# A change to a kernel

A Trainium2 kernel in Tile. Each change is traced through the code before it is run; then its result is given, and at the end why.

## The inputs

From the reference program:

~~~python
D_MODEL = 1024
BATCH = 1
SEQ = 256
DEPTH = 2
D_MIX = D_MODEL
W_GROUP = D_MIX // 4
HEAD_DIM = 64
ROT_DIM = HEAD_DIM // 4
ROPE_THETA = 500000.0
Q_BLOCK = 128
EPS = 1e-6
DSA_HEADS = W_GROUP // HEAD_DIM
IDX_HEADS = 8
IDX_DIM = 32
IDX_ROT = IDX_DIM // 4
DSA_TOPK = 256
NSA_HEADS = W_GROUP // HEAD_DIM
CMP_LEN = 32
CMP_STRIDE = 16
SLC_BLOCK = 64
SLC_TOPN = 16
WINDOW = 512
CONV_WIDTH = 3
POOL_GROUPS = 4
POOL_WINDOWS = (2, 4, 8, 16)
POOL_CH = W_GROUP // POOL_GROUPS
D_IN = sum(w for _, w in IN_SPLITS)
take_rows = jax.vmap(lambda a, i: a[i])
GRID_W = 64
CTX_LEN = 256
D_FF = 2816
GLA_HEADS = 4
GLA_DK = 64
GLA_DV = 128
GLA_QK = GLA_HEADS * GLA_DK
GLA_V = GLA_HEADS * GLA_DV
GLA_RANK = 16
GLA_TAU = 16.0
GLA_CHUNK = 64
MLA_HEADS = 4
MLA_D_NOPE = 128
MLA_D_ROPE = 64
MLA_D_V = 128
MLA_D_CQ = 384
MLA_D_CKV = 128
MLA_SCALE = (MLA_D_NOPE + MLA_D_ROPE) ** -0.5
NA_HEADS = 16
NA_HEAD_DIM = 64
NA_KH = 8
NA_KW = 16
ROPE_BASE = 10000.0
N_EVEN = (DEPTH + 1) // 2
def setup_inputs(seed=0):
    out = dict(first_inputs(seed))
    for name, value in second_inputs(seed + 1).items():
        if name != "x":
            out[name + "_2"] = value
    return out
def setup_inputs(seed=0):
    import zlib
    import numpy as np
    out = dict(_drawn_inputs(seed))
    spreads = {}
    factors = {'pe_cmp': 8.0,
     'gla_wg2_b_2': 2.948,
     'gla_norm_g_2': 8.0,
     'mla_q_norm_g_2': 8.0,
     'mla_kv_norm_g_2': 8.0,
     'na_rpb_2': 5.028}
    for name, (base, spread) in spreads.items():
        noise = np.random.default_rng([zlib.crc32(name.encode()), seed]).standard_normal(out[name].shape)
        drawn = base * np.exp(spread * noise) if base else spread * noise
        out[name] = __import__('jax').numpy.asarray(drawn.astype(out[name].dtype))
    for name, factor in factors.items():
        out[name] = (out[name] * factor).astype(out[name].dtype)
    return out
~~~

## The kernel

This version passes the check below. Parts that the changes do not touch are left out, as marked.

~~~python
import math
from contextlib import ExitStack
import numpy as np
import concourse.bass as bass
import concourse.tile as tile
from concourse import mybir
from concourse.masks import make_identity
from concourse._compat import with_exitstack
F32 = mybir.dt.float32
F32R = mybir.dt.float32r
BF16 = mybir.dt.bfloat16
I32 = mybir.dt.int32
U8 = mybir.dt.uint8
AF = mybir.ActivationFunctionType
OP = mybir.AluOpType
AX = mybir.AxisListType
PSUM = bass.MemoryType.PSUM
P = 128
D = 1024
KD = 8
# ... lines 21 to 43 left out
def _xs(w, n=512):
    K, N = w.shape
    return w.reshape(K // P, P, N // n, n).transpose(1, 2, 0, 3).reshape(P, -1)
def _ws(w):
    K, N = w.shape
    return w.reshape(K // P, P, N // P, P).transpose(1, 2, 0, 3).reshape(P, -1)
def _cols(v):
    return v.reshape(-1, P).T
def _tables():
    f = np.float32
# ... lines 54 to 60 left out
    def put(name, a):
        b = np.zeros((P, a.shape[1]), f)
# ... lines 63 to 65 left out
    for name, half in (("r16", 8), ("r8", 4)):
        c, s = rot(t, 500000.0, half)
        cc = np.concatenate([c, c], 1)
        ss = np.concatenate([-s, s], 1)
        put(name + "c", cc.reshape(2, P, -1).transpose(1, 0, 2).reshape(P, -1))
        put(name + "s", ss.reshape(2, P, -1).transpose(1, 0, 2).reshape(P, -1))
# ... lines 72 to 78 left out
    put("axc", np.concatenate([c, c], 1).reshape(2, P, -1).transpose(1, 0, 2).reshape(P, -1))
    put("axs", np.concatenate([-s, s], 1).reshape(2, P, -1).transpose(1, 0, 2).reshape(P, -1))
    ic = np.zeros((P, 2, 256), f)
    for ct in range(2):
        for g in range(2):
            win = (2, 4, 8, 16)[2 * ct + g]
            ic[64 * g:64 * g + 64, ct] = f(1) / np.minimum(t + 1, win).astype(f)
    put("icnt", ic.reshape(P, -1))
    q = np.arange(P)
    tri = np.where(q[None, :] <= q[:, None], f(0), f(NEG))
    put("tri", tri)
    cm = np.zeros((P, 2, 16), f)
    for m in range(2):
        cm[:, m, :] = np.where((np.arange(16) * 16 + 31)[None, :] <= (q + 128 * m)[:, None], f(0), f(NEG))
    cm[:, :, 15] = NEG
    put("cmask", cm.reshape(P, -1))
    sel = np.zeros((P, 4), f)
    for g in range(0, P, 32):
        for w in range(2):
            sel[g + w, w] = 1
            sel[g + w, 2 + w] = 0.25
    put("sel", sel)
    tab = np.ascontiguousarray(np.concatenate(out, 1))
    lm = np.zeros((P, 7, P), f)
    for n, sft in enumerate((32, 16, 8, 4, 2, 1, 64)):
        lm[:, n] = ((q[:, None] // (2 * sft) == q[None, :] // (2 * sft)) & (q[:, None] // sft != q[None, :] // sft))
    return tab, names, lm.reshape(P, -1)
def pack(i):
    a = {}
    f = {k: np.asarray(v) for k, v in i.items()}
    a["x"] = f["x"].reshape(256, D)
    a["ctx"] = f["ctx_2"].reshape(256, D)
    a["w1"] = np.stack([np.concatenate(
        [np.concatenate([f["w_in"][l][:, _OFF[n][0]:sum(_OFF[n])] for n in g], 1).reshape(KD, P, -1).transpose(1, 0, 2).reshape(P, -1)
         for g in XS1] + [_ws(f["w_in"][l][:, _OFF[n][0]:sum(_OFF[n])]) for n in WS1], 1) for l in range(2)])
    a["w1o"] = np.stack([_xs(f["w_out"][l]) for l in range(2)])
    a["cmp"] = np.stack([np.concatenate([f[n][l].reshape(16, P, 64).transpose(1, 0, 2).reshape(P, -1)
                                         for n in ("w_cmp_k", "w_cmp_v")], 1) for l in range(2)])
    a["poolw"] = f["pool_w"]
    a["ada"] = np.stack([_xs(f["ada_w_2"][l]) for l in range(2)])
    a["adab"] = f["ada_b_2"]
    a["adabc"] = np.stack([_cols(f["ada_b_2"][l]) for l in range(2)], 1)
    for n in (1, 2):
        wi = f[f"ffn{n}_w_in_2"]
        a[f"f{n}i"] = np.stack([wi[l].reshape(KD, P, 2, NFT, P).transpose(1, 3, 2, 0, 4).reshape(P, -1) for l in range(2)])
        wo = f[f"ffn{n}_w_out_2"]
        a[f"f{n}o"] = np.stack([wo[l].reshape(NFT, P, 2, 512).transpose(1, 2, 0, 3).reshape(P, -1) for l in range(2)])
    ev = f["even_w_in_2"][0]
    c = {n: ev[:, o:o + w] for n, (o, w) in _EOFF.items()}
    pm = np.concatenate([np.arange(0, 64, 2), np.arange(1, 64, 2)])
    cat = np.concatenate([c["ckv"], c["kr"][:, pm], c["cq"]], 1)
    a["ev"] = np.concatenate([_ws(c["q"]), _ws(c["k"]),
                              np.concatenate([c["lf"], c["lb"]], 1).reshape(KD, P, 32).transpose(1, 0, 2).reshape(P, -1),
                              _xs(c["v"]), _ws(c["r"]), _xs(cat, 288)], 1)
    uq = f["mla_w_uq_2"][0].reshape(384, 4, 192)
    nope = np.ascontiguousarray(uq[:, :, :128]).reshape(384, 512)
    rp = np.ascontiguousarray(uq[:, :, 128:][:, :, pm]).reshape(384, 256)
    a["uq"] = np.concatenate([_ws(nope), _xs(rp, 256)], 1)
    ukv = f["mla_w_ukv_2"][0].reshape(128, 4, 256)
    a["ukv"] = np.concatenate([ukv[:, :, :128].reshape(128, 512), ukv[:, :, 128:].reshape(128, 512)], 1)
    a["evo"] = _xs(f["even_w_out_2"][0])
    wg = np.zeros((32, 512), np.float32)
# ... lines 141 to 147 left out
    bias = np.full((64, 16, 7, 64), NEG, np.float32)
# ... lines 149 to 151 left out
    a["bias"] = bias.reshape(64, -1)
    cv = [_cols(f["norm_w"][l]) for l in range(2)]
    cv += [np.stack([_cols(f["conv_w"][l, j]) for j in range(3)], 2).reshape(P, 6) for l in range(2)]
    cv += [_cols(f["pool_scale"][l]) for l in range(2)]
    cv += [np.concatenate([f["pe_cmp"][l].reshape(16, 2, 64).transpose(1, 2, 0).reshape(P, 16)]) for l in range(2)]
    cv += [_cols(f["gla_bg_f_2"][0]), _cols(f["gla_bg_b_2"][0]), _cols(f["gla_norm_g_2"][0]),
           _cols(f["mla_q_norm_g_2"][0]), _cols(f["mla_kv_norm_g_2"][0])]
    cv += [np.stack([_cols(f["c_2"][0]), _cols(f["c_ctx_2"])], 2).reshape(P, 16)]
    a["cols"] = np.concatenate(cv, 1)
    a["fnw"] = f["final_norm_w"].reshape(1, D)
    tab, _, lm = _tables()
    a["tab"] = tab
    a["lmask"] = lm
    return {k: np.ascontiguousarray(v) for k, v in a.items()}
FB1 = ((0, 3), 1.0, 0.5)
FF1 = (0.5, 0.5)
# ... lines 168 to 173 stand in the diff
NCOLS = 89
class Kern:
    def __init__(self, ctx, tc, A, out, stage=None):
        self.ctx, self.tc, self.nc, self.A, self.out = ctx, tc, tc.nc, A, out
        self.stage = stage
        nc = self.nc
        self.cp = ctx.enter_context(tc.tile_pool(name="cp", bufs=1))
        self.wp = ctx.enter_context(tc.tile_pool(name="wp", bufs=3))
        self.sp = ctx.enter_context(tc.tile_pool(name="sp", bufs=4))
        self.dp = ctx.enter_context(tc.tile_pool(name="dp", bufs=1, space=bass.MemoryType.DRAM))
        cp = self.cp
        _, self.tn, _ = _tables()
        self.nm = 0
        ntab = sum(w for _, w in self.tn.values())
# ... lines 188 to 197 left out
        self.trib = cp.tile([P, P], BF16, name="trib")
        nc.vector.tensor_copy(self.trib, self.T("tri"))
        self.XTH = cp.tile([P, KD, 512], F32R, name="XTH")
        self.XTL = cp.tile([P, KD, 512], F32R, name="XTL")
        self.mod, self.grow = [], []
        for l in range(2):
            self.mod.append(cp.tile([P, 9, KD, 2], F32, name=f"mod{l}"))
# ... lines 205 to 211 stand in the diff
        self.X = [self.tl(pool, [P, D], f"X{m}") for m in range(2)]
        self.C = [self.tl(pool, [P, D], f"C{m}") for m in range(2)]
    def T(self, name):
        o, w = self.tn[name]
        return self.tab[:, o:o + w]
    def bank(self, tag):
        self.nm += 1
# ... lines 219 to 223 left out
    def fill(self, n):
        self.frac += n
        n = int(self.frac + 1e-9)
        self.frac -= n
        while n > 0 and self.gens:
            try:
                next(self.gens[0])
                n -= 1
            except StopIteration:
                self.gens.pop(0)
    def settle(self):
        while self.mid:
            self.fill(1)
    def need(self, l, c):
        while (l, c) not in self.done:
            self.fill(1)
    def small(self, shape, tag, dt=F32, bufs=None):
        self.nm += 1
        return self.sp.tile(shape, dt, tag=tag, name=f"{tag}{self.nm}", bufs=bufs)
    def act(self, out, in_, func=AF.Copy, **kw):
        self.nc.scalar.activation(out, in_, func, **kw)
    def copy_any(self, out, in_):
        self.alt ^= 1
        if self.alt:
            self.nc.scalar.activation(out, in_, AF.Copy)
# ... lines 249 to 267 stand in the diff
        pool, tag, bufs = ring or (self.wp, "wr", 4)
        raw = pool.tile([P, 1024], F32, tag=tag, name=f"wr{self.nm}", bufs=bufs)
        self.nc.sync.dma_start(raw[:, :w], src[:, off:off + w])
        return raw
    def wload(self, src, off, w):
        nc = self.nc
        raw = self.wraw(src, off, w)
# ... lines 275 to 281 stand in the diff
            eng = nc.gpsimd
        eng.tensor_sub(lo[:, :w], raw[:, :w], h[:, :w].bitcast(F32))
        return h, lo
    def mm3(self, out, lh, ll, rh, rl, start, stop):
        nc = self.nc
        nc.tensor.matmul(out, lh, rh, start=start, stop=False)
        nc.tensor.matmul(out, lh, rl, start=False, stop=False)
        nc.tensor.matmul(out, ll, rh, start=False, stop=stop)
# ... lines 290 to 292 left out
    def stack_q(self, QA, QB, p, scale=1.0):
# ... lines 294 to 300 left out
        else:
            nc.vector.scalar_tensor_tensor(QA[b], p[a], scale, QA[a].bitcast(F32), op0=OP.mult, op1=OP.subtract)
            nc.vector.scalar_tensor_tensor(QB[a], p[b], scale, QB[b].bitcast(F32), op0=OP.mult, op1=OP.subtract)
    def stack_k(self, H, L, p, scale=1.0):
# ... lines 305 to 307 left out
        for r in (slice(0, 64), slice(64, P)):
            if scale == 1.0:
                nc.vector.tensor_sub(L[r], p, H[r].bitcast(F32))
            else:
                nc.vector.scalar_tensor_tensor(L[r], p, scale, H[r].bitcast(F32), op0=OP.mult, op1=OP.subtract)
# ... lines 313 to 315 left out
    def xs_steps(self, outs, src, off, n, ntok0, mt, K=8, xh=None, xl=None, k0=0, tag="A"):
        xh = self.XTH if xh is None else xh
        xl = self.XTL if xl is None else xl
        outs += [self.bank(tag) for _ in range(mt)]
        kk = 1024 // n
        for u in range(0, K, kk):
# ... lines 322 to 329 left out
            yield
    def xs(self, *a, **kw):
        outs = []
        for _ in self.xs_steps(outs, *a, **kw):
            pass
        return outs
    def ws(self, out, h, lo, ts, K=8, xh=None, xl=None, k0=0, n=P):
        xh = self.XTH if xh is None else xh
        xl = self.XTL if xl is None else xl
# ... lines 339 to 352 left out
    def xt_scaled(self, rows, g, t0):
        nc = self.nc
        def ev(k, p):
# ... lines 356 to 358 left out
            nc.vector.scalar_tensor_tensor(lo, p, g[:, k:k + 1], h.bitcast(F32), op0=OP.mult, op1=OP.subtract)
        self.tr_rows(rows, ev)
    def xt_mod(self, l, ch, who):
# ... lines 362 to 364 left out
        mod = self.mod[l]
        rows, t0 = (self.X, self.C)[who], 256 * who
        def ev(k, p):
# ... lines 368 to 371 left out
            tmp = self.small([P, 256], "modt", bufs=3)
            nc.vector.tensor_scalar(tmp, p, sc, sh, op0=OP.mult, op1=OP.add)
# ... lines 374 to 376 left out
    def gate_rows(self, l, j, who, pool):
        self.need(l, 3 * j + 2)
        self.nm += 1
        gb = pool.tile([P, D], F32, tag="gb", name=f"gb{self.nm}", bufs=self.gbn)
        self.nc.gpsimd.dma_start(gb, self.grow[l][j][who:who + 1].to_broadcast([P, D]))
        return gb
    def accum(self, z, n, p, gb, first):
        nc = self.nc
        cs = slice(n * 512, (n + 1) * 512)
        self.nm += 1
        t = self.accp.tile([P, 512], F32, tag="acc", name=f"acc{self.nm}", bufs=2)
        nc.vector.tensor_mul(t, p, gb[:, cs])
        if first:
            nc.vector.scalar_tensor_tensor(z[:, cs], z[:, cs], ALPHA, t, op0=OP.mult, op1=OP.add)
        else:
            nc.vector.tensor_add(z[:, cs], z[:, cs], t)
    def layernorm(self, rows):
        nc = self.nc
        n = len(rows)
        mv = self.small([P, 4, 2], "lnmv")
        for m, z in enumerate(rows):
            st = self.small([P, 2, 6], "lnst")
# ... lines 399 to 401 left out
        v = self.small([P, 4], "lnv")
        nc.vector.tensor_scalar_add(v[:, :n], mv[:, :n, 1], EPS)
        y = self.rsqrt(v[:, :n], n)
        for m, z in enumerate(rows):
            nc.vector.tensor_scalar(z, z, mv[:, m, 0:1], y[:, m:m + 1], op0=OP.subtract, op1=OP.mult)
    def sumsq(self, dst, src, w):
        junk = self.small([P, D], "junk", BF16, bufs=1)
        self.act(junk[:, :w], src, AF.Square, accum_out=dst)
    def ada(self, l, chunks):
        nc = self.nc
        src = self.A["ada"][l]
        bcol = self.adabc[:, l]
        for c in chunks:
            for n in range(2):
                cs = slice(n * 512, (n + 1) * 512)
                gate = c % 3 == 2
                if gate:
                    bg = self.small([2, 512], "bg", bufs=1)
                    nc.gpsimd.dma_start(bg, self.A["adab"][l:l + 1, c * D + n * 512:c * D + (n + 1) * 512].to_broadcast([2, 512]))
                self.mid = True
                p = self.bank(self.adat)
                for u in range(4):
                    raw = self.wraw(src, (2 * c + n) * 4096 + u * 1024, 1024, self.ring)
                    for j in range(2):
                        g = 64 * (u % 2) + 32 * j
                        nc.tensor.matmul(p[g:g + 32], self.cs[:, 2 * u + j], raw[:, j * 512:(j + 1) * 512], start=u < 2,
                                         stop=u > 1, tile_position=(0, g))
                    if u == 1:
                        yield
                md = self.small([P, 512], "md", bufs=1)
                self.act(md, p)
                yield
                pt = self.bank(self.adat)
                sel = self.T("sel")
                if gate:
                    gr = md[:2]
                    f = 0.25 if c != 5 else 1.0
                    nc.tensor.matmul(pt[:2, :], sel[:, 2:4] if c != 5 else sel[:, 0:2], md, start=True, stop=True)
                    nc.vector.scalar_tensor_tensor(gr, bg, f, pt[:2, :], op0=OP.mult, op1=OP.add)
                    nc.gpsimd.dma_start(self.grow[l][c // 3][:, cs], gr)
                else:
                    for k in range(4):
                        nc.tensor.matmul(pt[:, 2 * k:2 * k + 2], md[:, k * P:(k + 1) * P], sel[:, 0:2], start=True, stop=True)
                    o = self.mod[l][:, c, 4 * n:4 * n + 4]
                    b = bcol[:, 8 * c + 4 * n:8 * c + 4 * n + 4, None].to_broadcast([P, 4, 2])
                    nc.vector.scalar_tensor_tensor(o, pt[:, :8].rearrange("p (k w) -> p k w", w=2), 1.0 if c % 3 == 1 else 0.0, b,
                                                   op0=OP.add, op1=OP.add)
                self.mid = False
                if n:
                    self.done.add((l, c))
                yield
    def ada_in(self):
        nc = self.nc
        c = self.cols[:, C_CC:C_CC + 16]
        t = self.small([P, 16], "adt", bufs=1)
        self.act(t, c, AF.Tanh, scale=0.5)
        s = self.small([P, 16], "ads", bufs=1)
        nc.vector.scalar_tensor_tensor(s, t, 1.0, c, op0=OP.add, op1=OP.mult)
        self.cs = self.cp.tile([P, KD, 32], F32, name="cs")
        nc.vector.memset(self.cs, 0.0)
        nc.vector.tensor_scalar_mul(self.cs[:, :, 0:2], s.rearrange("p (k w) -> p k w", w=2), 0.5)
        self.adabc = self.cp.tile([P, 2, 72], F32, name="adabc")
        nc.scalar.dma_start(self.adabc, self.A["adabc"])
    def ffn_in(self, wi, ft, hid, ts, hs, pool, tag):
# ... lines 466 to 478 left out
        nc.vector.scalar_tensor_tensor(t, t, 1.0, pgu[0], op0=OP.add, op1=OP.mult)
        nc.vector.tensor_mul(t, t, pgu[1])
        self.split(hid[:, 0, hs], hid[:, 1, hs], t)
    def ffn_out(self, wo, n, f0, f1, hid, tiles, tag):
        outs = [self.bank(tag) for _ in tiles]
        for u in range(f0, f1, 2):
# ... lines 485 to 492 left out
            yield
        for (z, gb, c0), o in zip(tiles, outs):
            self.accum(z, n, o, gb, f0 == 0)
    def ffn_one(self, name, l, who, pool, G):
        rows = (self.X, self.C)[who]
# ... lines 498 to 500 left out
        for f0 in range(0, NFT, G):
            f1 = min(f0 + G, NFT)
            hid = []
            for ft in range(f0, f1):
# ... lines 505 to 507 left out
                yield
            for n in range(2):
                yield from self.ffn_out(wo, n, f0, f1, hid, [(z, gb, m * P) for m, z in enumerate(rows)], "A")
        self.layernorm(rows)
    def ffn_two(self, name, l, pool, order, after, fills=(0, 0)):
# ... lines 513 to 515 left out
        for f0 in range(0, NFT, G):
# ... lines 517 to 529 left out
            def tiles(w):
                if w not in gbs:
                    gbs[w] = self.gate_rows(l, 0 if name == "f1" else 2, w, pool)
                return [((self.X, self.C)[w][m], gbs[w], 256 * w + m * P) for m in range(2)]
            if f1 < NFT:
                for n in range(2):
                    for _ in self.ffn_out(wo, n, f0, f1, hid, tiles(order[0]) + tiles(order[1]), "A"):
                        self.fill(fills[1])
            else:
                if fills is FF2:
                    self.fill(1000)
                for w in order:
                    for n in range(2):
                        for _ in self.ffn_out(wo, n, f0, f1, hid, tiles(w), "A"):
                            pass
                    self.layernorm((self.X, self.C)[w])
                    after(w)
    def mixer_out(self, src, l, who, pool):
        gb = self.gate_rows(l, 1, who, pool)
        rows = (self.X, self.C)[who]
# ... lines 550 to 554 left out
    def rope(self, v, cos, sin, half, tag):
        nc = self.nc
        p, m, nh, _ = v.shape
        r = 2 * half
        self.nm += 1
        t1 = self.tp.tile([P, m, nh, r], F32, tag=tag + "1", name=f"{tag}1_{self.nm}", bufs=1)[:p]
        t2 = self.tp.tile([P, m, nh, r], F32, tag=tag + "2", name=f"{tag}2_{self.nm}", bufs=1)[:p]
        cb = cos[:, :, None, :].to_broadcast([p, m, nh, r])
        for j in range(m):
            cb = cos[:, j, None, :].to_broadcast([p, nh, r])
            s1 = sin[:, j, None, 0:half].to_broadcast([p, nh, half])
            s2 = sin[:, j, None, half:r].to_broadcast([p, nh, half])
# ... lines 567 to 570 left out
    def softmax(self, src, Pt, G, scale, ssum, clamp=False):
        nc = self.nc
        mx = self.small([P, 16], "smx")
        nc.vector.tensor_reduce(mx[:, :G], src, axis=AX.X, op=OP.max)
        if clamp:
            nc.vector.tensor_scalar(mx[:, :G], mx[:, :G], -1.0e20, -scale, op0=OP.max, op1=OP.mult)
# ... lines 577 to 580 left out
    def silu2(self, out, p, shape):
# ... lines 582 to 584 left out
        self.nc.vector.scalar_tensor_tensor(out, t, 1.0, p, op0=OP.add, op1=OP.mult)
    def layer1(self, l, b1):
        nc, A, X = self.nc, self.A, self.X
        src = A["w1"][l]
        ss = self.small([P, 2], "ss")
        for m in range(2):
            self.sumsq(ss[:, m:m + 1], X[m], D)
        nc.vector.tensor_scalar(ss, ss, 1.0 / D, EPS, op0=OP.mult, op1=OP.add)
        y = self.rsqrt(ss, 2)
        xn = []
        for m in range(2):
            r = b1.tile([P, D], F32, tag="t4", name=f"xn{l}{m}", bufs=5)
            nc.vector.tensor_scalar_mul(r, X[m], y[:, m:m + 1])
            xn.append(r)
        self.fill(FB1[0][l])
# ... lines 600 to 615 left out
        wi = self.small([P, 2, 8], "wi")
        nc.vector.tensor_scalar_mul(wi, R0[:, :, 480:488], 1.0 / 16.0)
        gt = self.small([P, 2, 12], "gt")
        self.act(gt, R0[:, :, 488:500], AF.Tanh, scale=0.5)
        nc.vector.tensor_scalar(gt, gt, 0.5, 0.5, op0=OP.mult, op1=OP.add)
        qiT = b1.tile([P, 2, 256], F32, tag="qiT", name=f"qiT{l}")
        kd = b1.tile([P, 2, 4, P], F32, tag="t4", name=f"kd{l}", bufs=5)
        for m in range(2):
            nc.vector.tensor_copy(kd[:, m, 0].rearrange("p (r w) -> p r w", w=32),
                                  R0[:, m, None, 256:288].to_broadcast([P, 4, 32]))
            for j in range(3):
                nc.vector.tensor_copy(kd[:, m, 1 + j].rearrange("p (r w) -> p r w", w=64),
                                      R0[:, m, None, 288 + 64 * j:352 + 64 * j].to_broadcast([P, 2, 64]))
# ... lines 629 to 653 left out
        for kv in range(2):
# ... lines 655 to 658 left out
            for m in range(2):
                nc.vector.tensor_copy(dd[:, m].rearrange("p (r w) -> p r w", w=64),
                                      R2[:, m, None, 64 * kv:64 * kv + 64].to_broadcast([P, 2, 64]))
                nc.tensor.transpose(pt[:, m * P:(m + 1) * P], dd[:, m], self.ident)
            blk = b1.tile([P, 16, 15], F32, tag="blk", name=f"blk{l}{kv}", bufs=2)
            for par in range(2):
                ps = slice(64 * par, 64 * par + 64)
                for half in range(2):
                    o = par + 16 * half
                    v = pt[ps, 16 * half:16 * half + 240].rearrange("p (n a b) -> p b a n", n=15, b=2)[:, par]
                    nc.vector.tensor_add(blk[ps, 8 * half:8 * half + 8, :], v,
                                         pe[ps, 8 * half:8 * half + 8, None].to_broadcast([64, 8, 15]))
# ... lines 671 to 676 left out
        nc.vector.tensor_copy(kcd[:15].rearrange("p (r w) -> p r w", w=64), KV[:15, None, 0, :].to_broadcast([15, 2, 64]))
        pt = self.pB()
# ... lines 679 to 681 left out
        zz = self.small([P, 16], "zz", bufs=1)
# ... lines 683 to 687 left out
        for m in range(2):
# ... lines 689 to 691 left out
            for h0 in range(4):
# ... lines 693 to 699 left out
                for j in range(2):
# ... lines 701 to 704 left out
                    else:
                        nc.vector.scalar_tensor_tensor(work, s, wi[:, m, h:h + 1], work, op0=OP.mult, op1=OP.add)
            nc.vector.scalar_tensor_tensor(work[:, nk - P:nk], self.T("tri"), 3.0e8, work[:, nk - P:nk],
                                           op0=OP.mult, op1=OP.add)
            mx8 = self.small([P, 8], "mx8")
# ... lines 710 to 712 left out
            nc.vector.tensor_scalar(work, work, -3.2e38, NEG, op0=OP.is_gt, op1=OP.mult)
            Pt = [b1.tile([P, 4, 256], F32, tag="t4", name=f"P{l}{m}{j}", bufs=5)[:, :, :nk] for j in range(3)]
            ssum = self.small([P, 16], "ssum")
            qs = slice(m * P, (m + 1) * P)
            for h0 in (0, 2):
# ... lines 718 to 723 left out
                nc.vector.tensor_add(v, v, work[:, None, :].to_broadcast([P, 2, nk]))
                self.softmax(v, Pt[0][:, h0:h0 + 2], 2, 0.125, ssum[:, h0:h0 + 2])
            for h in range(4):
# ... lines 727 to 729 left out
                nc.tensor.matmul(v[:, :, nk - P:], self.identb, self.trib[:, None, :].to_broadcast([P, 2, P]), start=False,
                                 stop=True)
                self.softmax(v, Pt[1 + h // 2][:, 2 * (h % 2):2 * (h % 2) + 2], 2, 0.125, ssum[:, 4 + 2 * h:6 + 2 * h])
            sc = self.small([P, 4, 15], "sc", bufs=2)
# ... lines 734 to 738 left out
            nc.vector.tensor_add(sc, pv[:, :, :15], cm[:, m, None, :15].to_broadcast([P, 4, 15]))
            pcm = self.small([P, 4, 15], "pcm", bufs=2)
            self.softmax(sc, pcm, 4, 0.125, ssum[:, 12:16], clamp=True)
            nc.vector.tensor_scalar_max(ssum[:, 12:16], ssum[:, 12:16], 1e-30)
            cf = self.small([P, 16], "cf")
# ... lines 744 to 780 left out
            nc.vector.tensor_mul(ov[:, 0:4], v0[:, 0:4], cf[:, 0:4, None].to_broadcast([P, 4, 64]))
            nc.vector.tensor_mul(t2v, v0[:, 4:8], cf[:, 12:16, None].to_broadcast([P, 4, 64]))
            nc.vector.tensor_mul(tv, O[1].rearrange("p (h d) -> p h d", d=64), cf[:, 4:12, None].to_broadcast([P, 8, 64]))
# ... lines 784 to 789 left out
        def wtile():
            h, lo = self.wload(src, off + wsi[0] * 1024, 1024)
            wsi[0] += 1
            p = self.bank("F")[:, :256]
            self.ws(p, h, lo, slice(0, 256))
            self.fill(FB1[1])
            return p
        sg = b1.tile([P, 4, 256], F32, tag="sg", name=f"sg{l}")
        for j in range(4):
            self.silu2(sg[:, j], wtile(), [P, 256])
        def gated(k, p):
            tmp = self.small([P, 256], "modt", bufs=3)
# ... lines 802 to 806 left out
        for j in range(2):
            self.act(u[:, j], wtile())
        for j in range(2):
            nc.vector.tensor_mul(u[:, j], u[:, j], wtile())
            w = self.cols[:, C_CONV + 6 * l + 3 * j:C_CONV + 6 * l + 3 * j + 3]
            nc.vector.tensor_scalar_mul(yv[:, j], u[:, j], w[:, 2:3])
            for d in (1, 2):
                nc.vector.scalar_tensor_tensor(yv[:, j, d:], u[:, j, :256 - d], w[:, 2 - d:3 - d], yv[:, j, d:],
                                               op0=OP.mult, op1=OP.add)
        for j in range(2):
            nc.vector.tensor_mul(yv[:, j], yv[:, j], wtile())
        for j in range(2):
            self.nm += 1
            s2 = b1.tile([P, 256], F32, tag="s2", name=f"s2_{self.nm}", bufs=2)
            self.silu2(s2, wtile(), [P, 256])
# ... lines 822 to 829 left out
        for j in range(2):
            du = b1.tile([P, 256], F32, tag="k1", name=f"du{l}{j}", bufs=4)
            self.act(du, wtile())
# ... lines 833 to 858 left out
        for j, yd in enumerate(yds):
            self.nm += 1
            s2 = b1.tile([P, 256], F32, tag="s2", name=f"s2_{self.nm}", bufs=2)
            self.silu2(s2, wtile(), [P, 256])
# ... lines 863 to 867 left out
        for n in range(2):
            outs = []
            for _ in self.xs_steps(outs, A["w1o"][l], n * 4096, 512, 0, 2, xh=self.MTH, xl=self.MTL):
                self.fill(FB1[2])
            for m in range(2):
                cs = slice(n * 512, (n + 1) * 512)
                nc.vector.scalar_tensor_tensor(X[m][:, cs], outs[m], 0.5, X[m][:, cs], op0=OP.mult, op1=OP.add)
    def final1(self, b1):
        nc, X = self.nc, self.X
        fw = b1.tile([P, D], F32, tag="t4", name="fw", bufs=5)
        nc.scalar.dma_start(fw, self.A["fnw"].to_broadcast([P, D]))
        ss = self.small([P, 2], "ss")
        for m in range(2):
            self.sumsq(ss[:, m:m + 1], X[m], D)
        nc.vector.tensor_scalar(ss, ss, 1.0 / D, EPS, op0=OP.mult, op1=OP.add)
        y = self.rsqrt(ss, 2)
        for m in range(2):
            nc.vector.scalar_tensor_tensor(X[m], X[m], y[:, m:m + 1], fw, op0=OP.mult, op1=OP.mult)
    def tl(self, pool, shape, tag, bufs=1, dt=F32):
        self.nm += 1
        return pool.tile(shape, dt, tag=tag, name=f"{tag}_{self.nm}", bufs=bufs)
    def even_gates(self, pools, pr, wtile, w0):
        nc, A, tl = self.nc, self.A, self.tl
# ... lines 891 to 898 left out
        lr = tl(pr, [32, 512], "lr")
        self.act(lr, p[:32])
        wg = tl(pr, [32, 512], "wg")
        nc.scalar.dma_start(wg, A["wg2"])
        msk = tl(pr, [P, 512], "smask")
        nc.gpsimd.memset(msk, 1.0)
        nc.gpsimd.memset(msk.rearrange("p (c t) -> p c t", t=64)[:, :, 0:1], 0.0)
        def put(i, j, scale):
            p = wtile()
# ... lines 908 to 911 left out
        bg = self.cols[:, C_BG:C_BG + 4]
        for d in range(2):
            G = tl(pr, [P, 2, 512], "G")
            az = tl(pr, [P, 2, 512], "az")
            for j in range(2):
                p = self.pB()
                nc.tensor.matmul(p, wg[:, d * 256 + j * P:d * 256 + (j + 1) * P], lr, start=True, stop=True)
                b = bg[:, 2 * d + j:2 * d + j + 1]
                pv = p.rearrange("p (s t) -> p s t", s=2)
                self.act(az[:, :, j * 256:(j + 1) * 256], pv, AF.Abs, bias=b)
                nc.vector.tensor_scalar(G[:, :, j * 256:(j + 1) * 256], pv, b, 0.0, op0=OP.add, op1=OP.min)
# ... lines 923 to 927 left out
            for st in range(2):
                B = self.FB[st][:, d * 512:(d + 1) * 512]
                nc.vector.tensor_tensor_scan(B, msk, G[:, st], 0.0, op0=OP.mult, op1=OP.add)
# ... lines 931 to 941 left out
    def even_rest(self, g, pr, wtile):
        nc, tl, src = self.nc, self.tl, self.A["ev"]
        outs = []
        yield from self.xs_steps(outs, src, 4096 + 256, 512, 0, 4)
        for m in range(4):
            self.act(self.V[m], outs[m])
        self.left = 1
        self.R = [tl(pr, [P, 576], "mr", 4) for m in range(4)]
        for c in range(2):
            outs = []
            yield from self.xs_steps(outs, src, 12288 + 256 + c * 8 * 288, 288, 0, 4)
            for m in range(4):
                self.act(self.R[m][:, c * 288:(c + 1) * 288], outs[m][:, :288])
        ps = []
        for j in range(4):
            ps.append(wtile())
            yield
        for j, p in enumerate(ps):
            t = tl(pr, [P, 512], "sil", 2)
            self.act(t, p, AF.Tanh, scale=0.5)
            nc.vector.scalar_tensor_tensor(self.sr[:, j], t, 1.0, p, op0=OP.add, op1=OP.mult)
        self.left = 0
    def gla_stream(self, st, g, fills):
# ... lines 965 to 987 left out
        def base():
            for par, p in enumerate(scores(kq[:, 0], kq[:, 1], diag)):
                nc.vector.tensor_mul(AD[:, par], p.rearrange("p (a n) -> p a n", a=4),
                                     self.ident[:, None, :].to_broadcast([P, 4, P]))
        def level(s):
# ... lines 993 to 997 left out
            if s < 64:
                c1 = FB[:, 0:1026].rearrange("p (a w) -> p a w", w=513)[:, :, s - 1:512:2 * s]
                nc.vector.tensor_sub(o[:, :, :, 0], c1[:, :, :, None].to_broadcast(sh), ab(FB[:, 0:1024], s)[:, :, :, 0])
                c2 = FB[:, 513:513 + 1022].rearrange("p (a w) -> p a w", w=511)[:, :, s - 1:511:2 * s]
                nc.vector.tensor_sub(o[:, :, :, 1], ab(FB[:, 512:1536], s)[:, :, :, 1], c2[:, :, :, None].to_broadcast(sh))
                self.act(kf, kf, AF.Exp, scale=1.0 / 16.0)
            else:
                f, b = (ab(FB[:, 0:1024], s)[:, i] for i in range(2))
                fe = f[:, :, 0, s - 1:s].to_broadcast([P, nm, s])
                te = (tb.rearrange("p (m b) -> p m b", b=2) if s == 64 else tb2.rearrange("p (m b) -> p m b", b=2))
                te = te[:, :, 0:1].to_broadcast([P, nm, s])
# ... lines 1009 to 1016 left out
        def take(n, s, KQ):
            if s < 128:
                for par, p in enumerate(scores(KQ[:, 0], KQ[:, 1], diag)):
                    nc.vector.copy_predicated(AD[:, par], self.lm[:, n, None, :].to_broadcast([P, 4, P]),
# ... lines 1021 to 1035 left out
        if st == 1:
            nc.vector.tensor_sub(ee[:, 0], f[:, :, 255:256].to_broadcast([P, 2, 256]), f)
            self.act(ee[:, 0], ee[:, 0], AF.Exp, scale=1.0 / 16.0)
            self.act(ee[:, 1], b, AF.Exp, scale=1.0 / 16.0)
        else:
            nc.vector.tensor_sub(ee[:, 1], tot[:, :, None].to_broadcast([P, 2, 256]), b)
# ... lines 1042 to 1045 left out
        nc.vector.tensor_mul(e2, e2, kq[:, 1 - st, None].to_broadcast([P, 2, 512]))
        self.fill(fills)
        while st == 1 and self.left > 1:
# ... lines 1049 to 1067 left out
        for it in range(2):
            qs = slice(it * P, (it + 1) * P)
            oo = tl(g, [P, 512], f"KQ", 2)
            ss = self.small([P, 4], "gss")
# ... lines 1072 to 1087 left out
            nc.vector.tensor_scalar(ss, ss, 1.0 / P, EPS, op0=OP.mult, op1=OP.add)
            y = self.rsqrt(ss, 4)
            for par in range(2):
                nc.vector.tensor_mul(oo.rearrange("p (j a d) -> p a j d", j=2, a=2)[:, par], pp[par],
                                     y[:, 2 * par:2 * par + 2, None].to_broadcast([P, 2, P]))
            orow.append(oo)
            self.fill(fills)
        while self.left:
            self.fill(1)
        def gated(k_, p):
            tmp = self.small([P, 256], "modt", bufs=3)
            nc.vector.scalar_tensor_tensor(tmp, p, self.gn, self.sr[:, k_, T], op0=OP.mult, op1=OP.mult)
            self.split(self.XTH[:, k_, T], self.XTL[:, k_, T], tmp)
        self.tr_rows(orow, gated, nk=4)
    def mla_latents(self, e, g):
        nc, tl, R = self.nc, self.tl, self.R
        axc = self.T("axc").rearrange("p (m r) -> p m r", m=2)
        axs = self.T("axs").rearrange("p (m r) -> p m r", m=2)
        cH, cL = self.XTH[:, 4:8], self.XTL[:, 4:8]
        self.tp = g
        ss = self.small([P, 8], "mss", bufs=2)
        for m in range(4):
            self.sumsq(ss[:, m:m + 1], R[m][:, 0:128], 128)
            self.sumsq(ss[:, 4 + m:5 + m], R[m][:, 192:576], 384)
        nc.vector.tensor_scalar(ss[:, :4], ss[:, :4], 1.0 / 128, EPS, op0=OP.mult, op1=OP.add)
        nc.vector.tensor_scalar(ss[:, 4:], ss[:, 4:], 1.0 / 384, EPS, op0=OP.mult, op1=OP.add)
        y = self.rsqrt(ss, 8)
        self.kr = krH, krL = [tl(e, [P, 512], f"kr{i}", dt=F32R) for i in range(2)]
        pt = self.pA()
        for m in range(4):
            self.act(R[m][:, 0:128], R[m][:, 0:128], scale=y[:, m:m + 1])
            nc.vector.tensor_scalar_mul(R[m][:, 192:576], R[m][:, 192:576], y[:, 4 + m:5 + m])
            if m < 2:
                self.rope(R[m][:, None, None, 128:192], axc[:, m:m + 1], axs[:, m:m + 1], 32, "rpm")
            k_ = tl(g, [P, P], "krd", 2)
            nc.vector.tensor_copy(k_.rearrange("p (r w) -> p r w", w=64), R[m][:, None, 128:192].to_broadcast([P, 2, 64]))
            nc.tensor.transpose(pt[:, m * P:(m + 1) * P], k_, self.ident)
        self.split(krH, krL, pt)
        yield
        for k in range(4):
            gk = self.cols[:, C_QN + k:C_QN + k + 1]
            c0 = 192 + k * P if k < 3 else 0
            pt = self.pA()
            for m in range(4):
                nc.tensor.transpose(pt[:, m * P:(m + 1) * P], R[m][:, c0:c0 + P], self.ident)
            self.act(cH[:, k], pt, AF.Copy, scale=gk)
            nc.vector.scalar_tensor_tensor(cL[:, k], pt, gk, cH[:, k].bitcast(F32), op0=OP.mult, op1=OP.subtract)
            yield
    def mla(self, g):
        nc, A, tl = self.nc, self.A, self.tl
# ... lines 1138 to 1144 left out
        for h in range(4):
# ... lines 1146 to 1149 left out
            nc.vector.scalar_tensor_tensor(qn[h][:, 1], p, MLA_SCALE, qn[h][:, 0].bitcast(F32), op0=OP.mult, op1=OP.subtract)
            yield
# ... lines 1152 to 1159 left out
        yield
# ... lines 1161 to 1164 left out
        yield
# ... lines 1166 to 1171 left out
        yield
# ... lines 1173 to 1185 left out
        def second(h, st, Ps, nk):
            PT = [self.attn_t(Pt, nk, g, "F") for Pt in Ps]
# ... lines 1188 to 1196 left out
        for h in range(4):
# ... lines 1198 to 1201 left out
            for st in (1, 0):
                cur = first(h, st, kn)
                yield
                if last:
                    second(*last)
                    yield
                last = cur
        second(*last)
    def attn_p(self, p, nk, pool):
        nc = self.nc
        mx = self.small([P, 4], "amx")
# ... lines 1213 to 1221 left out
        pt = self.bank(tag)
# ... lines 1223 to 1228 left out
    def odd_values(self, e, order):
        V = [self.tl(e, [P, D], f"nv{m}") for m in range(4)]
# ... lines 1231 to 1237 left out
        nc, A, tl = self.nc, self.A, self.tl
# ... lines 1239 to 1277 left out
                                         PTs[m][:, kt * P:(kt + 1) * P], start=kt == 0, stop=kt == 3)
            self.split(self.NH[:, h2], self.NL[:, h2], o[:, :256])
    def run(self):
        tc, nc, A = self.tc, self.nc, self.A
        stage = self.stage or 99
        self.gbn = 2
        save = [self.dp.tile([P, D], F32, name=f"save{i}") for i in range(4)]
        with tc.tile_pool(name="xc", bufs=1) as xc:
# ... lines 1286 to 1293 stand in the diff
                with tc.tile_pool(name="ps1", bufs=2, space=PSUM) as ps:
                    self.ps, self.banks, self.trt, self.adat = ps, {"A": 2, "B": 3, "F": 2, "G": 1}, "B", "G"
                    self.gens, self.ring = [self.ada(0, range(9)), self.ada(1, range(9))], (b1, "wa", RING[0])
# ... lines 1297 to 1308 stand in the diff
                self.xt_mod(0, 0, 0)
            with tc.tile_pool(name="ff1", bufs=1) as ff:
                self.accp = ff
                self.ring = (ff, "wa", RING[1])
                self.ffn_two("f1", 0, ff, (1, 0), lambda w: self.xt_mod(0, 3, w) if stage > 4 else None, FF1)
                self.settle()
            self.ring = None
            if stage == 4:
# ... lines 1317 to 1323 stand in the diff
            for i, t in enumerate(self.X + self.C):
                nc.gpsimd.dma_start(t, save[i])
            with tc.tile_pool(name="mo", bufs=1) as g:
                self.gbn, self.accp = 1, g
                self.mixer_out(A["evo"], 0, 1, g)
                if stage > 5:
                    self.xt_mod(0, 6, 1)
                self.mixer_out(A["evo"], 0, 0, g)
                if stage > 5:
# ... lines 1333 to 1339 stand in the diff
                if stage == 6:
                    return self.store()
                self.ffn_two("f1", 1, ff, (1, 0), lambda w: self.xt_mod(1, 3, w) if stage > 7 else None)
            if stage == 7:
                return self.store()
# ... lines 1345 to 1351 stand in the diff
                    ps3 = tc.tile_pool(name="ps3", bufs=2, space=PSUM)
                    self.ps, self.banks = ps3.__enter__(), {"P": 2, "S": 3, "T": 2, "O": 1}
                    self.odd(e2, V)
                gb = self.gate_rows(1, 1, 0, e)
                for n in range(2):
                    outs = self.xs(A["nao"], n * 4096, 512, 0, 2, xh=self.NH, xl=self.NL, tag="P")
                    for m in range(2):
                        self.accum(self.X[m], n, outs[m], gb, True)
                self.layernorm(self.X)
                ps3.__exit__(None, None, None)
            if stage == 8:
                return self.store()
# ... lines 1364 to 1370 stand in the diff
            self.store()
    def even(self):
        tc, nc, A, tl = self.tc, self.nc, self.A, self.tl
        with tc.tile_pool(name="ev", bufs=1) as g:
            self.lm = tl(g, [P, 7, P], "lm", dt=U8)
            self.gn = tl(g, [P, 1], "gn")
            nc.vector.tensor_scalar_mul(self.gn, self.cols[:, C_GN:C_GN + 1], 0.5)
            self.S = [tl(g, [P, 2, P], f"S{d}") for d in range(2)]
            self.sr = tl(g, [P, 4, 512], "sr")
            off = [0]
            def wtile():
# ... lines 1382 to 1385 left out
                return p
            with tc.tile_pool(name="gc", bufs=1) as gc:
                pools = (g, gc)
                self.V = [tl(pools[m // 2], [P, 512], f"V{m}") for m in range(4)]
                with tc.tile_pool(name="pr", bufs=1) as pr:
                    lmf = tl(pr, [P, 1024], "az")
                    nc.gpsimd.dma_start(lmf[:, :896], A["lmask"])
                    nc.vector.tensor_copy(self.lm.rearrange("p a b -> p (a b)"), lmf[:, :896])
                    self.even_gates(pools, pr, wtile, 4096)
                    off[0] = 8192 + 256
                    self.left = 2
                    late, self.gens = self.gens, [self.even_rest(g, pr, wtile), self.mla_latents(g, pr)]
                    self.gla_stream(1, g, 1)
                    self.fill(1000)
            with tc.tile_pool(name="ml", bufs=1) as ml:
                self.gens = [self.mla(ml)]
                self.gla_stream(0, g, 2)
                self.fill(1000)
                self.gens = late
                self.fill(LATE)
                self.settle()
    def store(self):
        for m in range(2):
            self.nc.sync.dma_start(self.out[m * P:(m + 1) * P, :], self.X[m])
        if self.stage:
            for m in range(2):
                self.nc.sync.dma_start(self.out[(2 + m) * P:(3 + m) * P, :], self.C[m])
@with_exitstack
def tile_block(ctx: ExitStack, tc: tile.TileContext, A, out, stage=None):
    Kern(ctx, tc, A, out, stage).run()
def kernel(**inputs):
# ... lines 1417 to 1420 left out
    arrays, A = {}, {}
    for name, a in packed.items():
        arrays[f"in_{name}_dram"] = a
        A[name] = nc.dram_tensor(f"in_{name}_dram", a.shape, mybir.dt.from_np(a.dtype), kind="ExternalInput").ap()
    out = nc.dram_tensor("out_0_dram", (256, D), F32, kind="ExternalOutput").ap()
# ... lines 1426 to 1428 left out
    return r.results[0]["out_0_dram"].reshape(1, 256, D)
~~~

## The check

Each version is built for the chip and then run in the instruction-level simulator with its race detector on. The run must end, and the outputs must be finite and agree with the reference within bounds. A version can fail by a data race, a semaphore race, a deadlock, NaN or inf, wrong values, a read of memory that it has not written, or a refusal by the build. The simulator fills memory that was never written with NaN and refuses most reads of bytes that still belong to an earlier tile. Tile gives a tile its slot at its first write; tiles of one tag take their slots in the order in which the code first writes them, while other ready work may be reordered; a deadlock over slots is found when the kernel is built. The race detector takes semaphore waits and drains, with what follows from them, as order. Queue order serves between TensorE's matmuls and transposes, except in the row-tile case below; on another engine it does not order a compute instruction's write after an earlier compute instruction's read, whatever the distance. It also counts as data races, when nothing orders them, two engines on one PSUM bank and 32-partition quadrant, reads included; two matmuls from different row tiles of one tiling mode into one bank and quadrant; and two Pool instructions in which different Q7 cores both read or both write the same 16 partitions, the cores being counted from each operand's start partition. A wait on an engine's compute instruction covers its earlier compute instructions. Most reads of SBUF or PSUM bytes last written under another tensor's name are refused, padding included.

## Change 1, to the kernel above

~~~diff
--- before.py
+++ after.py
@@ -168,6 +168,7 @@
 FF2 = (0.7, 0.7)
 LATE = 18
 RING = (2, 4, 4)
+RSQ = (1, 0, 0, 0, 0)
 GS = (0.3, 0.8, 0.5, 0.5, 0.5)
 C_NW, C_CONV, C_PS, C_PE = 0, 16, 28, 32
 C_BG, C_GN, C_QN, C_KN, C_CC = 64, 68, 69, 72, 73
@@ -205,7 +206,7 @@
             self.grow.append([self.dp.tile([2, D], F32, name=f"g{l}{c}") for c in range(3)])
         self.gens, self.mid, self.done, self.frac = [], False, set(), 0.0
         self.ring = None
-        self.gacc, self.gshare = 0.0, GS[0]
+        self.gacc, self.phase = 0.0, 0
         self.alt = 0
         self.nm = 0
     def rows(self, pool):
@@ -249,19 +250,19 @@
         else:
             self.nc.vector.tensor_copy(out, in_)
     def rsqrt(self, v, n):
-        nc = self.nc
+        ve = self.nc.gpsimd if RSQ[self.phase] else self.nc.vector
         j = self.small([P, 8], "nwj", I32)
         y = self.small([P, 8], "nwy", I32)
         t = self.small([P, 8], "nwt")
         vi = v.bitcast(I32)
-        nc.vector.tensor_single_scalar(j[:, :n], vi, 1, op=OP.arith_shift_right)
-        nc.vector.tensor_scalar(y[:, :n], j[:, :n], -1.0, float(0x5F3759DF), op0=OP.mult, op1=OP.add)
+        ve.tensor_single_scalar(j[:, :n], vi, 1, op=OP.arith_shift_right)
+        ve.tensor_scalar(y[:, :n], j[:, :n], -1.0, float(0x5F3759DF), op0=OP.mult, op1=OP.add)
         yf = y[:, :n].bitcast(F32)
         t = t[:, :n]
         for _ in range(3):
-            nc.vector.tensor_mul(t, yf, yf)
-            nc.vector.scalar_tensor_tensor(t, t, -0.5, v, op0=OP.mult, op1=OP.mult)
-            nc.vector.scalar_tensor_tensor(yf, t, 1.5, yf, op0=OP.add, op1=OP.mult)
+            ve.tensor_mul(t, yf, yf)
+            ve.scalar_tensor_tensor(t, t, -0.5, v, op0=OP.mult, op1=OP.mult)
+            ve.scalar_tensor_tensor(yf, t, 1.5, yf, op0=OP.add, op1=OP.mult)
         return yf
     def wraw(self, src, off, w, ring=None):
         self.nm += 1
@@ -275,7 +276,7 @@
         h = self.wp.tile([P, 1024], F32R, tag="wh", name=f"wh{self.nm}", bufs=4)
         self.act(h[:, :w], raw[:, :w])
         lo = self.wp.tile([P, 1024], F32R, tag="wl", name=f"wl{self.nm}", bufs=4)
-        self.gacc += self.gshare
+        self.gacc += GS[self.phase]
         eng = nc.vector
         if self.gacc >= 1:
             self.gacc -= 1
@@ -1286,8 +1287,6 @@
             self.rows(xc)
             for m in range(2):
                 nc.sync.dma_start(self.X[m], A["x"][m * P:(m + 1) * P, :])
-            for m in range(2):
-                nc.scalar.dma_start(self.C[m], A["ctx"][m * P:(m + 1) * P, :])
             self.ada_in()
             with tc.tile_pool(name="b1", bufs=1) as b1:
                 self.tp = b1
@@ -1297,12 +1296,14 @@
                     self.layer1(0, b1)
                     if stage == 1:
                         return self.store()
+                    for m in range(2):
+                        nc.gpsimd.dma_start(self.C[m], A["ctx"][m * P:(m + 1) * P, :])
                     self.layer1(1, b1)
                     self.xt_mod(0, 0, 1)
                     self.settle()
                 ps2 = tc.tile_pool(name="ps2", bufs=2, space=PSUM)
                 self.ps, self.banks, self.trt = ps2.__enter__(), {"A": 4, "B": 2, "F": 2}, "F"
-                self.adat, self.gshare = "F", GS[1]
+                self.adat, self.phase = "F", 1
                 self.final1(b1)
                 if stage == 2:
                     return self.store()
@@ -1317,7 +1318,7 @@
                 return self.store()
             for i, t in enumerate(self.X + self.C):
                 nc.gpsimd.dma_start(save[i], t)
-        self.gshare = GS[2]
+        self.phase = 2
         self.even()
         with tc.tile_pool(name="xd", bufs=1) as xc:
             self.rows(xc)
@@ -1333,7 +1334,7 @@
                     self.xt_mod(0, 6, 0)
             if stage == 5:
                 return self.store()
-            self.gbn, self.gshare = 2, GS[1]
+            self.gbn, self.phase = 2, 1
             with tc.tile_pool(name="ff2", bufs=1) as ff:
                 self.accp, self.ring = ff, (ff, "wa", RING[2])
                 self.ffn_two("f2", 0, ff, (1, 0), lambda w: self.xt_mod(1, 0, w) if stage > 6 else None, FF2)
@@ -1345,7 +1346,7 @@
             with tc.tile_pool(name="nm", bufs=1) as e:
                 self.NH = self.tl(e, [P, KD, 256], "NH", dt=F32R)
                 self.NL = self.tl(e, [P, KD, 256], "NL", dt=F32R)
-                self.gbn, self.accp, self.gshare = 1, e, GS[3]
+                self.gbn, self.accp, self.phase = 1, e, 3
                 with tc.tile_pool(name="na", bufs=1) as e2:
                     V = self.odd_values(e2, (1, 0))
                     ps2.__exit__(None, None, None)
@@ -1364,7 +1365,7 @@
             with tc.tile_pool(name="ps4", bufs=2, space=PSUM) as ps:
                 self.ps, self.banks = ps, {"A": 4, "B": 2, "F": 2}
                 with tc.tile_pool(name="ff3", bufs=1) as ff:
-                    self.accp, self.gshare = ff, GS[4]
+                    self.accp, self.phase = ff, 4
                     self.xt_mod(1, 6, 0)
                     for _ in self.ffn_one("f2", 1, 0, ff, 8):
                         pass
~~~

### Trace

1. The hunks in order.
 - The constant `RSQ = (1, 0, 0, 0, 0)` is added beside `GS`.
 - `__init__`: `self.gshare = GS[0]` becomes `self.phase = 0`; Python state only.
 - `rsqrt`: `ve` is the Pool engine where `RSQ[self.phase]` is nonzero. It touches tags nwj, nwy, nwt ([P, 8], SBUF pool `sp`, 4 slots) and the operand `v`.
 - `wload`: `self.gacc += GS[self.phase]`.
 - `run`: two ACT-queue loads of `self.C[m]` are removed ahead of `ada_in`.
 - `run`: two Pool-queue loads of `self.C[m]`, [128, 1024] F32, are added between `layer1(0, b1)` and `layer1(1, b1)`.
 - `run`: five assignments of `gshare` become phase 1, 2, 1, 3, 4.

2. Phase indices. Before: GS[0], GS[1] at ps2, GS[2] before `self.even()`, GS[1] before ff2, GS[3] at nm, GS[4] at ff3. After: 0, 1, 2, 1, 3, 4, in the same places. The pool `mo` inherited GS[2] and now inherits phase 2. Both tuples have five entries, so index 4 is legal. Every printed `wload` call therefore adds the same share as before, and the accumulator splits work between the engines as before. Is `phase` read before it is set? `__init__` sets it, and `run` comes later. Whether an omitted line still names `gshare` cannot be seen; the one printed reader was converted.

3. Which calls take the Pool path? Only phase 0 does, which lasts from `__init__` to `self.adat, self.phase = "F", 1`. The printed callers there are `y = self.rsqrt(ss, 2)` in `layer1(0, b1)` and in `layer1(1, b1)`. `final1` comes after phase 1 is set, so it stays on Vector. `layernorm`, `gla_stream` and `mla_latents` run in phase 1 or later. `xt_mod(0, 0, 1)` has no printed rsqrt. The generators from `self.ada` call no rsqrt, so a `fill` cannot bring one in with a different phase.

4. Operand memories. In `layer1`, `ss = self.small([P, 2], "ss")` comes from `sp`, which is SBUF. The tiles j, y and t are SBUF too. The Trainium skill page on PSUM forbids Pool any PSUM operand; none of the nine operand sets here is in PSUM.

5. Bytes and initialisation. n = 2. `ss[:, 0:1]` and `ss[:, 1:2]` are written by the Square activations' `accum_out`, then both columns by the Vector `tensor_scalar`. Pool first reads `vi = v.bitcast(I32)`, an alias of the same tile. `j[:, :2]` is written before it is read; `y[:, :2]` is written from j; `t[:, :2]` is written by `tensor_mul` before the next instruction reads it. Columns 2 to 7 are never read. No unwritten byte is reached.

6. Values, traced by hand for ss = 1.0. Bits are 0x3F800000. An arithmetic shift by 1 gives 0x1FC00000 = 532676608. Then -532676608 + 1597463007 = 1064786399, which is fp32 near 0.966. Could Pool arithmetic differ? The skill's GPSIMD page says the ordinary elementwise path computes in fp32, with the exact integer add reserved for a `TENSOR_TENSOR` of 32-bit integers. `tensor_scalar` has float immediates, so it rounds as Vector would, to a multiple of 64 near 1.06e9. That moves the seed by less than 1e-5 relative. Three Newton steps follow: y = 0.966 gives t = -0.4666, then y = 1.0334 * 0.966 = 0.998, then 0.99999, then 1 to fp32. Even different rounding in the seed would be removed. ss is positive after EPS, so the arithmetic shift brings in no sign bit.

7. Is each operation legal on Pool? `tensor_mul` on Pool is the ordinary `TENSOR_TENSOR` form. `tensor_single_scalar` with a shift on int32, `tensor_scalar` and `scalar_tensor_tensor` on Pool are new in the printed code; the passing kernel shows only `tensor_sub`, `memset` and DMAs there. The Trainium skill does not say that Pool lacks these, nor that it has them. The shift keeps int32 in and int32 out; the float operations stay on fp32 views or convert to int32 as before. This remains the open risk of a refusal, since no printed line closes it.

8. Races on the Pool chain. The chain is j, y, then three rounds of t, t, y. All operands are tiles of 128 partitions starting at partition 0, so core k reads and writes partitions 16k to 16k+15 in each. Does one core read what another wrote? It does not, because every operand starts at 0. In-place use is elementwise over two columns: `scalar_tensor_tensor(t, t, ...)` and `(yf, t, 1.5, yf)`. Tile derives the read-after-write and write-after-read dependencies from its access history, including the Vector write of `ss` to Pool and the Pool write of `yf` to `nc.vector.tensor_scalar_mul(r, X[m], y[:, m:m + 1])`. These are new cross-engine edges, and it generates their waits.

9. Slots of nwj, nwy, nwt. Each has 4 slots. Call 1 takes slot 0 from Pool, call 2 slot 1, and `final1` slot 2 from Vector. Later calls reuse slots; the fifth waits for the release of slot 0, whose last readers are the Pool chain and the `xn` scaling of layer 0. Neither depends on a later rsqrt, so no cycle forms.

10. The load of C. Who reads `self.C` before it is now written? The prefix with the new order is `self.rows(xc)`, X loads, `ada_in`, `layer1(0)`, C loads, `layer1(1)`, `xt_mod(0, 0, 1)`. The first reader is `rows, t0 = (self.X, self.C)[who]` with who = 1, after the loads. Printed `layer1` lines use X only, and `ada` uses `self.cs`, `adabc` and `grow`. The early `return self.store()` at stage 1 would read C unwritten, but `stage` defaults to None, then 99, so that return is not taken.

11. Slots and queue for C. Each C tile has its own tag with one slot in `xc`, allocated once in that pool; a later first write evicts nothing. Could the Pool queue block? Their destination bytes have no earlier tenant inside `xc`. Later Pool work such as the `bg` loads and `grow` stores does not feed them. Shape and dtype match (F32 to F32, [128, 1024]), legal on either kind of queue. Completion is tracked through Tile's semaphores, so issue order is not relied on.

12. The removed block. The ACT loads gave C before `ada_in`; the waits of C's readers now attach to the Pool DMAs. The X loads on SP stay.

13. Space. No tile is added or resized; C is in its pool either way. PSUM banks are untouched: 2 + 3 + 2 + 1 = 8 in ps1.

14. Weighing. The phase change is equivalent, C is written before its first reader, and the Pool chain computes the same recurrence on SBUF tiles with aligned cores. The riskiest new access is Pool's read of `ss` through `vi`, closed by the Vector write to the same tile `nc.vector.tensor_scalar(ss, ss, 1.0 / D, EPS, ...)` under a tracked dependency. What remains is a possible refusal of the shift or of `scalar_tensor_tensor` on Pool, which nothing printed settles. The forecast is a pass, with a build refusal as the likeliest alternative.

Verdict before the run: it passes the check (chance of passing: 75 in 100).

### Result

The version was refused by the build.

~~~text
AssertionError: tensor_scalar on nc.gpsimd: op0=arith_shift_right and op1=bypass must each be one of bypass, add, subtract, mult, max, min, is_equal, is_gt, is_ge, is_le, is_lt, the Pool engine's TENSOR_SCALAR op set (neuron-cc: NCC_IXCG966 "Instruction engine check failed (Pool)"; a bit-vector op pair is a Vector-engine-only form there, NCC_IBIR766). not_equal and the bit-vector ops run on nc.vector.tensor_scalar; divide, pow, mod and abs_max on neither engine's tensor_scalar
  line 1416, in tile_block: Kern(ctx, tc, A, out, stage).run()
  line 1296, in run: self.layer1(0, b1)
  line 594, in layer1: y = self.rsqrt(ss, 2)
  line 258, in rsqrt: ve.tensor_single_scalar(j[:, :n], vi, 1, op=OP.arith_shift_right)
~~~

## Trying a fix

Step 7 left this refusal open: line 258 gives `arith_shift_right` to `ve`, which is Pool at `RSQ[0]` = 1, outside the listed TENSOR_SCALAR set. The repair keeps that one shift on Vector; the multiply, the add and the Newton rounds stay on `ve`.

~~~diff
--- before.py
+++ after.py
@@ -256,5 +256,5 @@
         t = self.small([P, 8], "nwt")
         vi = v.bitcast(I32)
-        ve.tensor_single_scalar(j[:, :n], vi, 1, op=OP.arith_shift_right)
+        self.nc.vector.tensor_single_scalar(j[:, :n], vi, 1, op=OP.arith_shift_right)
         ve.tensor_scalar(y[:, :n], j[:, :n], -1.0, float(0x5F3759DF), op0=OP.mult, op1=OP.add)
         yf = y[:, :n].bitcast(F32)
~~~

The shift returns to the engine that ran it in the passing kernel. The next `tensor_scalar` uses only `mult` and `add`, both in the printed set. Tile orders Pool's read of `j` after the Vector write, and no tile or slot is added. The main risk is a second refusal hidden by the first: `scalar_tensor_tensor` on Pool is shown by no printed line of the passing kernel. That keeps the forecast moderate. Chance of passing: 60 in 100.

The patched version was refused by the build.

~~~text
ValueError: I-131: Engine Pool is invalid for TensorScalarPtr instruction. Must be DVE. A scalar_tensor_tensor runs only on the Vector engine (DVE), and the compiler refuses the program. Use nc.vector.scalar_tensor_tensor
  line 1416, in tile_block: Kern(ctx, tc, A, out, stage).run()
  line 1296, in run: self.layer1(0, b1)
  line 594, in layer1: y = self.rsqrt(ss, 2)
  line 264, in rsqrt: ve.scalar_tensor_tensor(t, t, -0.5, v, op0=OP.mult, op1=OP.mult)
~~~

### A second try, on top of the first

The first refusal is gone: the build passes line 258 and stops at line 264, at a fault which the first one hid. The message says that a `scalar_tensor_tensor` runs only on Vector. Change 1 made `ve` the Pool engine where `RSQ[0]` = 1, and both in-loop forms of each of the three rounds, in `rsqrt(ss, 2)` from `layer1`, go to it. The line for `yf` has the same fault. A repair has to supply the same recurrence in forms already accepted: `t * v` as a `tensor_mul`, then `-0.5` and `1.5` by one `tensor_scalar` with `mult` and `add`, then `yf * t` as a `tensor_mul`. Sending the two lines back to Vector would leave Pool little of the chain that the change moves.

~~~diff
--- before.py
+++ after.py
@@ -262,6 +262,7 @@
         for _ in range(3):
             ve.tensor_mul(t, yf, yf)
-            ve.scalar_tensor_tensor(t, t, -0.5, v, op0=OP.mult, op1=OP.mult)
-            ve.scalar_tensor_tensor(yf, t, 1.5, yf, op0=OP.add, op1=OP.mult)
+            ve.tensor_mul(t, t, v)
+            ve.tensor_scalar(t, t, -0.5, 1.5, op0=OP.mult, op1=OP.add)
+            ve.tensor_mul(yf, yf, t)
         return yf
     def wraw(self, src, off, w, ring=None):
~~~

Line 259 passed with `mult` and `add` on `ve`, and line 263 with `tensor_mul`, so the new lines use forms that the build took. The factor -0.5 is a power of two, so moving it past the product with `v` keeps the values in normal range. Each round has one more instruction, on Vector too in later phases; no tile is added and all operands start at partition 0. A later fault in the C loads or the Pool order remains possible but unlikely. Chance of passing: 87 in 100.

The patched version passed the check.

The run confirms that both refusals are gone and that the whole version passes; it was not run on a chip. The patch cures the fault for the check. It gives up Pool for the shift, which adds a Vector-to-Pool hand-off through `j`, and it adds three instructions to each `rsqrt`, in the Vector phases too. The two `scalar_tensor_tensor` lines could instead have stayed on Vector. No run tested the moved loads of C alone.

## Why change 1 failed

The message gives the first rule: on Pool, op0 and op1 of a `tensor_scalar` must both be in that engine's own op set, and `tensor_single_scalar` is held to it as well. There `bypass` is allowed and the shift is not.

The second message gives another rule, which goes by the instruction and not by its ops: a `scalar_tensor_tensor` is a Vector-only form, although `mult` and `add` are both in Pool's set. Before the change, `nc.vector` on every line of `rsqrt` kept the chain clear of both rules.

On a chip. The build refuses this version, so no program exists and nothing reaches a chip.

On a chip. The build refuses this version, so no program exists and nothing reaches a chip.

The trace in hindsight. Step 7 named both operations that the build then refused, the shift and `scalar_tensor_tensor`, but left them open, and step 14 ranked a pass above them. The printed code gave a warning: its compute on Pool was `eng.tensor_sub` and `memset`, while the shift and each `scalar_tensor_tensor` stood on `nc.vector`. Pool's exact set is in no line printed before the run and had to be known. The first message hid the second, so one refusal did not settle the rest of the chain.

Step 6 worked out values on Pool before legality was settled, so it describes a chain that cannot be built as written; the same holds for the words of step 14 that "the Pool chain computes the same recurrence". Its seed arithmetic is right: 1597463007 − 532676608 = 1064786399. In the patched version the multiply and add that form this seed, from the shift's result, do run on Pool. Step 4 speaks of "nine operand sets"; the chain has 2 + 3 × 3 = 11 instructions. The patched version passes with the phases and the loads of C as the change wrote them, which agrees with steps 2 and 10.

To carry over. When work moves from Vector to Pool, check before values or races that Pool has each instruction form, and check each op0 and op1 of a `tensor_scalar` against Pool's own op set. A shift or other bit-vector op is outside that set, and a `scalar_tensor_tensor` is refused on Pool whatever its ops.
